# A change to a kernel

A Trainium2 kernel in raw Bass. Each change is traced through the code before it is run; then its result is given, and at the end why.

## The inputs

From the reference program:

~~~python
D_MODEL = 1024
BATCH = 1
SEQ = 256
DEPTH = 2
HEAD_DIM = 64
ROT_DIM = HEAD_DIM // 4
ROPE_THETA = 500000.0
ATTN_SCALE = HEAD_DIM ** -0.5
EPS = 1e-6
NEG_INF = -1e30
MOBA_HEADS = 8
FOX_HEADS = 8
MOBA_BLOCK = 256
MOBA_TOPK = 3
MOBA_Q_CHUNK = 64
FOX_Q_BLOCK = 128
A_W = MOBA_HEADS * HEAD_DIM
B_W = FOX_HEADS * HEAD_DIM
EVEN_COLS = 3 * A_W + 4 * B_W + FOX_HEADS
EVEN_MIX_WIDTH = A_W + B_W
SWA_Q_HEADS = 16
SWA_KV_HEADS = 2
SWA_WINDOW = 128
ODD_COLS = (SWA_Q_HEADS + 2 * SWA_KV_HEADS) * HEAD_DIM
ODD_MIX_WIDTH = SWA_Q_HEADS * HEAD_DIM
PEER_HEADS = 8
PEER_N_KEYS = 128
PEER_N_EXPERTS = PEER_N_KEYS * PEER_N_KEYS
PEER_TOPK = 16
PEER_QUERY_DIM = 128
PEER_TOKEN_CHUNK = 128
N_EVEN = (DEPTH + 1) // 2
N_ODD = DEPTH // 2
kernel_name = "hybrid_moba_fox_swa_peer"
_drawn_inputs = setup_inputs
def setup_inputs(seed: int = 0) -> dict:
    key = jax.random.key(seed)
    ks = jax.random.split(key, 20)
    f32 = jnp.float32
    def nrm(k, shape, scale):
        return jax.random.normal(k, shape, f32) * scale
    def gain(k, shape):
        return 1.0 + 0.05 * jax.random.normal(k, shape, f32)
    return {
        "x": jax.random.normal(ks[0], (BATCH, SEQ, D_MODEL), f32),
        "attn_norm": gain(ks[1], (DEPTH, D_MODEL)),
        "ffn_norm": gain(ks[2], (DEPTH, D_MODEL)),
        "ev_w_in": nrm(ks[3], (N_EVEN, D_MODEL, EVEN_COLS), D_MODEL ** -0.5),
        "ev_forget_bias": 2.0 + 0.1 * jax.random.normal(ks[4], (N_EVEN, FOX_HEADS), f32),
        "ev_q_norm_a": gain(ks[5], (N_EVEN, HEAD_DIM)),
        "ev_k_norm_a": gain(ks[6], (N_EVEN, HEAD_DIM)),
        "ev_q_norm_b": gain(ks[7], (N_EVEN, HEAD_DIM)),
        "ev_k_norm_b": gain(ks[8], (N_EVEN, HEAD_DIM)),
        "ev_w_out": nrm(ks[9], (N_EVEN, EVEN_MIX_WIDTH, D_MODEL), EVEN_MIX_WIDTH ** -0.5),
        "od_w_in": nrm(ks[10], (N_ODD, D_MODEL, ODD_COLS), D_MODEL ** -0.5),
        "od_q_norm": gain(ks[11], (N_ODD, HEAD_DIM)),
        "od_k_norm": gain(ks[12], (N_ODD, HEAD_DIM)),
        "od_sinks": nrm(ks[13], (N_ODD, SWA_Q_HEADS), 0.5),
        "od_w_out": nrm(ks[14], (N_ODD, ODD_MIX_WIDTH, D_MODEL), ODD_MIX_WIDTH ** -0.5),
        "peer_w_query": nrm(ks[15], (DEPTH, D_MODEL, PEER_HEADS * PEER_QUERY_DIM), D_MODEL ** -0.5),
        "peer_sub_keys": nrm(ks[16], (DEPTH, PEER_HEADS, 2, PEER_N_KEYS, PEER_QUERY_DIM // 2),
                             (PEER_QUERY_DIM // 2) ** -0.5),
        "peer_down": nrm(ks[17], (DEPTH, PEER_N_EXPERTS, D_MODEL), D_MODEL ** -0.5),
        "peer_up": nrm(ks[18], (DEPTH, PEER_N_EXPERTS, D_MODEL), 0.25),
    }
def setup_inputs(seed=0):
    import zlib
    import numpy as np
    out = dict(_drawn_inputs(seed))
    spreads = {}
    factors = {'ev_q_norm_a': 2.922,
     'ev_k_norm_a': 2.998,
     'ev_q_norm_b': 3.061,
     'ev_k_norm_b': 3.222,
     'od_q_norm': 4.161,
     'od_k_norm': 4.321,
     'od_sinks': 32.042}
    for name, (base, spread) in spreads.items():
        noise = np.random.default_rng([zlib.crc32(name.encode()), seed]).standard_normal(out[name].shape)
        drawn = base * np.exp(spread * noise) if base else spread * noise
        out[name] = __import__('jax').numpy.asarray(drawn.astype(out[name].dtype))
    for name, factor in factors.items():
        out[name] = (out[name] * factor).astype(out[name].dtype)
    return out
~~~

## The kernel

This version passes the check below. Parts that the changes do not touch are left out, as marked.

~~~python
from contextlib import ExitStack
import concourse.bass as bass
from concourse import mybir
ALU = mybir.AluOpType
ACT = mybir.ActivationFunctionType
F32 = mybir.dt.float32
BF16 = mybir.dt.bfloat16
U32 = mybir.dt.uint32
AX_X = mybir.AxisListType.X
P = 128
D = 1024
KT = D // P
HD = 64
HEADS = 16
EPS = 1e-6
NEG_INF = -1e30
BIG = 3.0e38
SCALE = HD ** -0.5
ROT = 8
CW = 512
PH = 8
TK = 16
NK = 128
EXPERTS = NK * NK
STAGES = [(0, 0), (0, 1), (1, 0), (1, 1)]
RING = 8
DIAGS = RING
WSLOTS = 2
AUGW = HD + 2
C_ID, C_M0, C_TRI, C_ONES, C_M1, C_COS, C_SIN, C_IOTA, C_EPS, C_END = 0, 128, 384, 512, 640, 896, 912, 928, 944, 945
CHUNKS = [[(CW * c, CW) for c in range(7)] + [(7 * CW, 8)], [(0, CW), (CW, CW), (2 * CW, 256)]]
UNITS = PH * TK // RING
AHEAD = 2
PIECE_CHUNKS = {"proj0": (0,), "proj1": (1,), "proj2": (2,)}
SIDE = [("proj", 1, c) for c in (6, 2, 5, 0)]
EARLY = SIDE[2:]
def schedule():
    steps = [("front", 0, "norm"), ("front", 0, "turn"), ("chunks", 0, (7, 0)), ("front", 1, "norm"),
             ("chunks", 0, (1,)), ("front", 0, "forget"), ("front", 1, "turn"), ("chunks", 0, (3,)),
             ("front", 0, "decay"), ("chunks", 0, (4, 2)), ("front", 0, "heads"), ("chunks", 0, (5, 6))]
    steps += [("front", 0, p) for p in ("attn", "out", "ffn", "wq0", "wq1", "topk0", "topk1", "gates0", "gates1")]
    steps += [("dots", 0), ("chunks", 1, (5, 0)), ("dots", 1), ("chunks", 1, (1, 3, 4, 7))]
    for s in range(4):
        steps.append(("open", s))
        if s == 0:
            own = ["topk2", "topk3 gates2", "topk4 gates3", "topk5 gates4", "topk6 gates5", "topk7 gates6", "gates7"]
            new = ["", "", "", "forget decay heads", "", "attn0", "attn1 attn2", "attn3", "out", "ffn wq0"]
        else:
            own = ["topk5 gates4", "topk6 gates5", "topk7 gates6", "gates7"]
            new = ["", "norm turn proj0", "proj1", "proj2", "heads attn0", "attn1", "attn2 attn3", "out", "", "ffn wq0"]
        new += ["topk0", "topk1 gates0", "wq1 topk2 gates1", "topk3 gates2", "topk4 gates3"]
        pieces = [[(s, p) for p in ps.split()] for ps in own] + [[] for _ in new[len(own):]]
        if s < 3:
            for at, ps in enumerate(new):
                pieces[at] += [(s + 1, p) for p in ps.split()]
        steps += [("front", f, p) for f, p in pieces.pop(0)]
        while not pieces[-1]:
            pieces.pop()
        at = 0
        for end, ps in enumerate(pieces, 1):
            if not ps:
                continue
            steps.append(("units", s, at, end))
            steps += [("front", f, p) for f, p in ps]
            at = end
        steps += [("units", s, at, UNITS - AHEAD)] * (at < UNITS - AHEAD) + [("close", s)]
    return steps
def companion(s, j):
    return (SIDE[j // KT], j % KT) if s == 0 else (None, None)
def next_scores(s, piece):
    return ({"topk0": 1, "topk3": 2, "topk4": 3} if s else {"topk2": 2, "topk4": 3}).get(piece)
def attn_heads(piece):
    return (0, HEADS) if piece == "attn" else (4 * int(piece[4]), 4 * int(piece[4]) + 4)
def head_span(l, c):
    if l == 0:
        return {0: (0, 8, 0), 1: (8, 8, 1), 3: (16, 8, 2), 4: (24, 8, 3)}.get(c)
    return ((0, 8, 0), (8, 8, 0), (16, 2, 1))[c]
def bank_uses():
    mm, tp, chunks = [], [], []
    def take(*uses):
        for use in uses:
            chunks.append(use)
            if use not in SIDE:
                mm.append(use)
    for step in SCHEDULE:
        if step[0] == "chunks":
            take(*[("proj", step[1], c) for c in step[2]])
        if step[0] == "open" and step[1] == 0:
            mm.append(("sc", 0, 1))
        if step[0] != "front":
            continue
        _, s, piece = step
        l = STAGES[s][0]
        if piece == "turn":
            tp += [("h1", s, i) for i in range(2)]
        elif piece in PIECE_CHUNKS:
# ... lines 97 to 112 left out
        elif piece in ("wq0", "wq1"):
# ... lines 114 to 119 left out
    return mm, tp, chunks
def chunk_places(chunks):
    places, rest = {}, 0
    for n, use in enumerate(chunks):
        if use in EARLY:
            places[use] = 4 + EARLY.index(use)
        elif use[1] == 0 or use in SIDE:
            places[use] = n % 4
        else:
            places[use] = 2 + rest % 2
            rest += 1
    return places
SCHEDULE = schedule()
def q_head(layer, j):
    return j if layer == 1 or j < 8 else 16 + j - 8
def k_head(layer, j):
    return 16 + j // 8 if layer == 1 else 8 + j if j < 8 else 24 + j - 8
def k_rows(layer, j):
    return HD if layer == 1 or j < 8 else AUGW
class Banks:
    def __init__(self, full, free, tensors, uses):
        self.full, self.free, self.tensors = full, free, tensors
        self.number = {u: n for n, u in enumerate(uses)}
    def bank(self, use):
        return self.tensors[self.number[use] % 2]
    def freed(self, use):
        return self.free[self.number[use] % 2]
    def wait_room(self, eng, use):
        n = self.number[use]
        if n >= 2:
            eng.wait_ge(self.free[n % 2], n // 2)
    def wait_full(self, eng, use):
        eng.wait_ge(self.full, self.number[use] + 1)
    def wait_evacuated(self, eng, use):
        n = self.number[use]
        eng.wait_ge(self.free[n % 2], n // 2 + 1)
def build(nc, x_in, consts, attn_norm, ffn_norm, w_in0, fbias, head_gains0, w_out0, w_in1,
          head_gains1, sinks, w_out1, w_query, keys_t, down, up, out):
    ctx = ExitStack()
    with ctx:
        def sb(name, shape, dt=F32):
            return ctx.enter_context(nc.sbuf_tensor(name, shape, dt))
        def sem(name):
            return ctx.enter_context(nc.semaphore(name))
# ... lines 164 to 167 left out
        ones = cst[:, C_ONES:C_ONES + P]
        iota = cst[:, C_IOTA:C_IOTA + TK]
        eps = cst[:, C_EPS:C_EPS + 1]
        down_rows = sb("down_rows", [P, RING, D])
# ... lines 172 to 178 left out
        weights = sb("weights", [P, WSLOTS, KT, CW])
        keys = sb("keys", [HD, 2 * PH, NK])
        raw = sb("raw", [P, 2 * D])
        squares = raw[:, 0:CW].rearrange("p (h d) -> p h d", d=HD)
        h_attn = raw[:, D:2 * D]
        h1_t = [h_ffn[:, 1, :].rearrange("p (a b) -> p a b", a=KT) if s == 1 else act_t for s in range(4)]
        attended = raw[:, 0:D]
        queries = raw[:, D:2 * D]
        aug = sb("aug", [P, 32, AUGW])
        q_t = sb("q_t", [AUGW, HEADS, P])
        k_t = sb("k_t", [AUGW, HEADS, 2 * P])
        v = sb("v", [P, 2, D])
        gate = sb("gate", [P, 2, CW])
        probs = sb("probs", [P, 2, 2 * P])
        onehot = probs[:, 0, :].rearrange("p (a b) -> p a b", a=TK)
        probs_t = sb("probs_t", [P, 2, 2 * P])
        ids = sb("ids", [P, 4 * PH * TK], U32)
        gates = sb("gates", [P, 4 * PH * TK])
        down_ids = sb("down_ids", [P, 2, RING], U32)
        up_ids = sb("up_ids", [P, 2, RING], U32)
        dots = sb("dots", [P, RING])
        gelus = sb("gelus", [P, RING])
        w_now = sb("w_now", [P, RING])
        g_heads = [sb("g_heads0", [P, 4, HD]), sb("g_heads1", [P, 2, HD])]
        sink = sb("sink", [P, HEADS])
        f_bias = sb("f_bias", [P, 8])
        sumsq = sb("sumsq", [P, 1])
# ... lines 206 to 211 left out
        neg_max = sb("neg_max", [P, HEADS])
        row_sum = sb("row_sum", [P, HEADS])
        sink_e = sb("sink_e", [P, HEADS])
        neg_sink = sb("neg_sink", [P, HEADS])
        top_v = sb("top_v", [P, 2, TK])
        top_i = sb("top_i", [P, 2, TK], U32)
        rest = sb("rest", [P, TK * TK])
        cand = sb("cand", [P, TK * TK])
        best_v = sb("best_v", [P, 2, TK])
        neg_best = sb("neg_best", [P, 2])
        best_i = sb("best_i", [P, TK], U32)
        top_if = sb("top_if", [P, 2, TK])
        half_i = sb("half_i", [P, TK], U32)
        half_f = sb("half_f", [P, TK])
        id_1 = sb("id_1", [P, TK])
        id_2 = sb("id_2", [P, TK])
        g_sum = sb("g_sum", [P, 2])
        def bank(name):
            return ctx.enter_context(nc.psum_tensor(name, [P, CW], F32))
        acc = [bank("acc0"), bank("acc1")]
        mm_banks = [bank("mm0"), bank("mm1")]
        tp_banks = [bank("tp0"), bank("tp1")]
        o_banks = [bank("o0"), bank("o1")]
        consts_in = sem("consts_in")
        x_in_sem = [sem("x_in0"), sem("x_in1")]
        attn_gain_in = sem("attn_gain_in")
        norms_in = sem("norms_in")
        small_in = sem("small_in")
# ... lines 240 to 254 left out
        ss2_ready, h2_ready = sem("ss2_ready"), sem("h2_ready")
        best_ready, gexp_ready, ids_ready = sem("best_ready"), sem("gexp_ready"), sem("ids_ready")
        down_in = [sem(f"down_in{i}") for i in range(RING)]
        up_in = [sem(f"up_in{i}") for i in range(RING)]
# ... lines 259 to 264 left out
        mm_uses, tp_uses, chunk_list = bank_uses()
        head_chunks = [u for u in chunk_list if u[0] == "proj" and head_span(STAGES[u[1]][0], u[2])]
        norm_no = {u: n for n, u in enumerate(head_chunks)}
        mm = Banks(mm_full, mm_free, mm_banks, mm_uses)
        tp = Banks(tp_full, tp_free, tp_banks, tp_uses)
# ... lines 270 to 274 left out
        chunk_at = halves[0:2] + [weights[:, 0], weights[:, 1]] + halves[2:4]
        def banks_of(use):
            return side if use in SIDE else mm
        def chunk_cols(use):
            kind, s, c = use
            return CHUNKS[STAGES[s][0]][c] if kind == "proj" else (CW * c, CW)
        def chunk_source(use):
            kind, s, c = use
            l = STAGES[s][0]
            a, w = chunk_cols(use)
            m = {"proj": (w_in0, w_in1), "out": (w_out0, w_out1), "wq": (w_query[0], w_query[1])}[kind][l]
            return m[:, a:a + w].rearrange("(kt p) n -> p kt n", p=P)
        def qk_group(s, g):
            l = STAGES[s][0]
            if g < 4:
                return [(q_head(l, j), j, k_rows(l, j)) for j in range(4 * g, 4 * g + 4)]
            if l == 0:
                return [(k_head(l, j), j, k_rows(l, j)) for j in range(4 * (g - 4), 4 * (g - 4) + 4)]
            return [(16 + i, i, HD) for i in range(2)]
        def v_cols(l, j):
            return slice(HD * j, HD * j + HD) if l == 0 else slice(HD * (j // 8), HD * (j // 8) + HD)
        def wait_residual(eng, s):
            for c in range(2):
                mm.wait_evacuated(eng, ("out", s, c))
        block = ctx.enter_context(nc.Block())
        @block.sync
        def _(sp):
            def layer_loads(l):
                sp.dma_start(gain_ffn[:, :], ffn_norm[l].partition_broadcast(P)).then_inc(norms_in, 16)
                sp.dma_start(keys[:, :, :], keys_t[:, l]).then_inc(keys_in, 16)
            def gain_load(l):
                sp.dma_start(gain_attn[:, :], attn_norm[l].partition_broadcast(P)).then_inc(attn_gain_in, 16)
            sp.dma_start(x[:, 0, :], x_in[0:P, :]).then_inc(x_in_sem[0], 16)
            gain_load(0)
            for use in chunk_list:
# ... lines 310 to 315 left out
                if number:
                    last = same_place[use][number - 1]
                    banks_of(last).wait_full(sp, last)
                w = chunk_cols(use)[1]
                sp.dma_start(chunk_at[place[use]][:, :, 0:w], chunk_source(use)).then_inc(weights_in[place[use]], 16)
# ... lines 321 to 329 left out
        def _(pool):
            def gather(table, rows, id_column, k, landed):
                pool.indirect_dma_start(
                    out=rows[:, k, :], out_offset=None, in_=table,
                    in_offset=bass.IndirectOffsetOnAxis(ap=id_column, axis=0)).then_inc(landed[k], 16)
            def slot(n, k, parity, table, rows, ids_now, staged, used, landed):
                if not (isinstance(n, int) and n <= 0):
                    pool.wait_ge(used, RING * n + k + 1 - RING)
                    pool.sem_inc(slots_claimed, 1)
                if k == 0:
                    nc.gpsimd.tensor_copy(ids_now[:, parity, :], ids[:, bass.ds(RING * n, RING)]).then_inc(staged, 1)
                    pool.wait_ge(staged, n + 1)
                    pool.sem_inc(slots_claimed, 1)
                gather(table, rows, ids_now[:, parity, k:k + 1], k, landed)
            def down_slot(n, k, parity):
                slot(n, k, parity, down, down_rows, down_ids, down_staged, dots_done, down_in)
            def up_slot(n, k, parity):
                slot(n, k, parity, up, up_rows, up_ids, up_staged, up_done, up_in)
            def head(g, last=False):
                if not last:
                    pool.wait_ge(ids_ready, g + 2)
                for half in range(2):
                    n = 2 * g + half
                    for k in range(RING):
                        if not last:
                            down_slot(n + AHEAD, k, half)
                        up_slot(n, k, half)
            mm.wait_full(pool, ("wq", 0, 1))
            pool.wait_ge(ids_ready, 1)
            for n in range(AHEAD):
                for k in range(RING):
# ... lines 361 to 367 left out
        def _(act):
            def evacuate(banks, use, dst, src):
                banks.wait_full(act, use)
                nc.scalar.copy(dst, src).then_inc(banks.freed(use), 1)
            def transposed(kind, s, dst=act_t):
                for i in range(2):
                    evacuate(tp, (kind, s, i), dst[:, 4 * i:4 * i + 4, :],
                             tp.bank((kind, s, i))[:, :].rearrange("p (a b) -> p a b", a=4))
            def projection(use):
# ... lines 377 to 391 left out
                elif c == 6:
                    banks.wait_full(act, use)
                    nc.scalar.activation(gate[:, t, :], b[:, :], ACT.Exp, scale=-1.0).then_inc(banks.freed(use), 1)
                if head_span(l, c):
                    a, n, _ = head_span(l, c)
# ... lines 397 to 401 left out
            def front(s, piece):
                l, t = STAGES[s]
                nkeys = (t + 1) * P
                if piece == "norm":
# ... lines 406 to 409 left out
                    if s == 1:
                        tp.wait_full(act, ("h1", 0, 1))
                    elif s:
                        tp.wait_full(act, ("pq", s - 1, 3))
# ... lines 414 to 423 left out
                elif piece == "forget":
# ... lines 425 to 427 left out
                    nc.scalar.activation(fz[:, t, 3, :], fz[:, t, 2, :], ACT.Ln, bias=1.0).then_inc(fln_ready, 1)
                elif piece == "heads":
                    if s:
                        mm.wait_full(act, ("sc", s - 1, 3))
                    for g in range(8 if l == 0 else 5):
                        heads = qk_group(s, g)
                        use = ("qk", s, g)
                        n, rows = len(heads), heads[0][2]
                        j = heads[0][1]
                        src = tp.bank(use)[0:rows, 0:n * P].rearrange("p (a b) -> p a b", a=n)
                        dst = q_t[0:rows, j:j + n, :] if g < 4 else k_t[0:rows, j:j + n, t * P:(t + 1) * P]
                        evacuate(tp, use, dst, src)
                elif piece.startswith("attn"):
                    first, end = attn_heads(piece)
                    def transposed_probs(j):
                        if j >= 2 or s:
                            act.wait_ge(pv_done, HEADS * s + j - 1)
                        evacuate(tp, ("PT", s, j), probs_t[:, j % 2, 0:nkeys], tp.bank(("PT", s, j))[:, 0:nkeys])
                        use, k = companion(s, j)
                        if k == KT - 1:
                            projection(use)
                    for j in range(first, end):
                        mm.wait_evacuated(act, ("S", s, j))
                        nc.scalar.activation(probs[:, j % 2, 0:nkeys], probs[:, j % 2, 0:nkeys], ACT.Exp,
                                             scale=-1.0, bias=neg_max[:, j:j + 1],
                                             accum_out=row_sum[:, j:j + 1]).then_inc(probs_ready, 1)
                        if j > first:
                            transposed_probs(j - 1)
                        if l == 1 and j % 8 == 7:
                            i = j // 8
                            act.wait_ge(sink_in_ready, 2 * t + i + 1)
                            nc.scalar.activation(sink_e[:, 8 * i:8 * i + 8], sink_e[:, 8 * i:8 * i + 8],
                                                 ACT.Exp).then_inc(sink_e_ready, 1)
                    transposed_probs(end - 1)
                elif piece == "out":
                    mm.wait_full(act, ("proj", s, (6, 7, 2, 2)[s]))
                    transposed("att", s)
                elif piece == "ffn":
                    wait_residual(act, s)
                    nc.scalar.activation(queries, x[:, t, :], ACT.Square, accum_out=sumsq[:, :]).then_inc(ss2_ready, 1)
                    act.wait_ge(ss2_ready, s + 1)
                    nc.scalar.activation(rms[:, :], sumsq[:, :], ACT.Sqrt, scale=1.0 / D, bias=eps).then_inc(rms2_ready, 1)
                    mm.wait_full(act, ("out", s, 1))
                    transposed("h2", s)
                elif piece in ("wq0", "wq1"):
                    c = int(piece[2])
                    evacuate(mm, ("wq", s, c), queries[:, CW * c:CW * c + CW], mm.bank(("wq", s, c))[:, :])
                    for g in (2 * c, 2 * c + 1):
# ... lines 476 to 482 left out
            def gelu(u):
                act.wait_ge(dots_done, RING * (u + 1))
                nc.scalar.activation(gelus[:, :], dots[:, :], ACT.Gelu).then_inc(gelu_done, 1)
            def unit(u, with_down=True):
                act.wait_ge(w_ready, u + 1)
                if not (isinstance(u, int) and u == 0):
                    act.wait_ge(diag_ready, RING * u)
                nc.scalar.copy(w_now[:, :], gates[:, bass.ds(RING * u, RING)]).then_inc(w_taken, 1)
                act.wait_ge(w_taken, u + 1)
                for k in range(RING):
                    if not (isinstance(u, int) and RING * u + k + 1 - DIAGS <= 0):
                        act.wait_ge(up_done, RING * u + k + 1 - DIAGS)
                    nc.scalar.activation(diags[:, k, :], ident, ACT.Copy, scale=w_now[:, k:k + 1]).then_inc(diag_ready, 1)
                if with_down:
                    gelu(u + AHEAD)
# ... lines 498 to 503 left out
            for step in SCHEDULE:
                if step[0] == "front":
                    front(*step[1:])
                elif step[0] == "chunks":
                    for c in step[2]:
                        projection(("proj", step[1], c))
                elif step[0] == "dots":
                    gelu(step[1])
# ... lines 512 to 522 left out
                elif step[0] == "close":
                    s = step[1]
                    for u in range(UNITS * (s + 1) - AHEAD, UNITS * (s + 1)):
                        unit(u, with_down=s < 3)
                    act.wait_ge(up_done, PH * TK * (s + 1))
                    for c in range(2):
                        nc.scalar.copy(x[:, STAGES[s][1], CW * c:CW * c + CW], acc[c][:, :]).then_inc(x_out_ready, 1)
        @block.tensor
        def _(pe):
            def transposes(kind, s, src):
                for i in range(2):
                    use = (kind, s, i)
                    tp.wait_room(pe, use)
                    for k in range(4):
                        last = nc.tensor.transpose(tp.bank(use)[:, k * P:(k + 1) * P],
                                                   src[:, (4 * i + k) * P:(4 * i + k + 1) * P], ident)
                    last.then_inc(tp_full, 1)
            def project(use, tiles=range(KT)):
                banks = banks_of(use)
                w = chunk_cols(use)[1]
                tokens = h1_t[use[1]] if use[0] == "proj" else act_t
                if tiles[0] == 0:
                    pe.wait_ge(weights_in[place[use]], 16 * (same_place[use].index(use) + 1))
                    banks.wait_room(pe, use)
                for k in tiles:
                    last = nc.tensor.matmul(banks.bank(use)[:, 0:w], tokens[:, k, :],
                                            chunk_at[place[use]][:, k, 0:w],
                                            start=(k == 0), stop=(k == KT - 1))
                if k == KT - 1:
                    last.then_inc(banks.full, 1)
            def key_scores(s, g):
                use = ("sc", s, g)
                tp.wait_evacuated(pe, ("pq", s, g))
                mm.wait_room(pe, use)
                for i in range(4):
                    last = nc.tensor.matmul(mm.bank(use)[:, i * NK:(i + 1) * NK], q_t[0:HD, 4 * g + i, :],
                                            keys[:, 4 * g + i, :], start=True, stop=True)
                last.then_inc(mm_full, 1)
            def front(s, piece):
                l, t = STAGES[s]
                nkeys = (t + 1) * P
                if piece == "turn":
                    pe.wait_ge(h1_ready, s + 1)
                    transposes("h1", s, h_attn)
                    for i in range(2):
                        tp.wait_evacuated(pe, ("h1", s, i))
                elif piece in PIECE_CHUNKS:
                    for c in PIECE_CHUNKS[piece]:
                        project(("proj", s, c))
                elif piece == "decay":
                    use = ("F", s)
                    pe.wait_ge(log_f_ready, s + 1)
                    mm.wait_room(pe, use)
                    if t:
                        nc.tensor.matmul(mm.bank(use)[:, 0:8], ones, log_f[:, 0, :], start=True, stop=False)
                    nc.tensor.matmul(mm.bank(use)[:, 0:8], tri, log_f[:, t, :], start=(t == 0),
                                     stop=True).then_inc(mm_full, 1)
                elif piece == "heads":
                    pe.wait_ge(aug_ready, s + 1)
                    for g in range(8 if l == 0 else 5):
                        use = ("qk", s, g)
                        tp.wait_room(pe, use)
                        for i, (place, _, rows) in enumerate(qk_group(s, g)):
                            last = nc.tensor.transpose(tp.bank(use)[0:rows, i * P:(i + 1) * P], aug[:, place, 0:rows], ident)
                        last.then_inc(tp_full, 1)
                elif piece.startswith("attn"):
# ... lines 589 to 591 left out
                    def scores(j):
                        use = ("S", s, j)
                        rows = k_rows(l, j)
                        mm.wait_room(pe, use)
                        kj = j if l == 0 else j // 8
                        nc.tensor.matmul(mm.bank(use)[:, 0:nkeys], q_t[0:rows, j, :], k_t[0:rows, kj, 0:nkeys],
                                         start=True, stop=True).then_inc(mm_full, 1)
                    def values(j):
                        use = ("PT", s, j)
                        tp.wait_evacuated(pe, use)
                        if j % 8 == 0 and s:
                            pe.wait_ge(o_free, 2 * (s - 1) + j // 8 + 1)
                        o = o_banks[j // 8][:, (j % 8) * HD:(j % 8 + 1) * HD]
                        for i in range(t + 1):
                            last = nc.tensor.matmul(o, probs_t[:, j % 2, i * P:(i + 1) * P], v[:, i, v_cols(l, j)],
                                                    start=(i == 0), stop=(i == t))
                        last.then_inc(pv_done, 1)
# ... lines 609 to 656 left out
            def residual(s):
                wait_residual(pe, s)
                if s:
                    pe.wait_ge(x_out_ready, 2 * s)
                else:
                    for use in EARLY:
                        side.wait_evacuated(pe, use)
                for c in range(2):
                    nc.tensor.matmul(acc[c][:, :], ident, x[:, STAGES[s][1], CW * c:CW * c + CW], start=True, stop=False,
                                     skip_group_check=True)
            def unit(u, last=False):
                for k in range(RING):
                    pe.wait_ge(diag_ready, RING * u + k + 1)
                    pe.wait_ge(up_in[k], 16 * (u + 1))
                    for c in range(2):
                        ins = nc.tensor.matmul(acc[c][:, :], diags[:, k, :], up_rows[:, k, CW * c:CW * c + CW],
                                               start=False, stop=(last and k == RING - 1), skip_group_check=True)
                    ins.then_inc(up_done, 1)
# ... lines 675 to 698 left out
        def _(dve):
            steps = [0]
            def tick(ins):
                steps[0] += 1
                return ins.then_inc(dve_step, 1)
            def settle():
                dve.wait_ge(dve_step, steps[0])
            def link(ins):
                tick(ins)
                settle()
            def norm(x_t, gain, dst):
                link(nc.vector.reciprocal(rstd[:, :], rms[:, :]))
                return nc.vector.scalar_tensor_tensor(dst, x_t, rstd[:, 0:1], gain[:, :], ALU.mult, ALU.mult)
            def top16(values, place_v, place_i, scratch):
                link(nc.vector.max(place_v[:, 0:8], values))
                tick(nc.vector.max_index(place_i[:, 0:8], place_v[:, 0:8], values))
                link(nc.vector.match_replace(scratch, place_v[:, 0:8], values, -BIG))
                link(nc.vector.max(place_v[:, 8:16], scratch))
                return nc.vector.max_index(place_i[:, 8:16], place_v[:, 8:16], scratch)
            def projection(use):
                _, s, c = use
                l = STAGES[s][0]
                if head_span(l, c):
                    a, n, gain = head_span(l, c)
                    dve.wait_ge(squares_ready, norm_no[use] + 1)
                    nc.vector.tensor_reduce(head_ss[:, 0:n], squares[:, 0:n, :], AX_X, ALU.add).then_inc(head_ss_ready, 1)
                    dve.wait_ge(head_rms_ready, norm_no[use] + 1)
                    link(nc.vector.reciprocal(head_ss[:, 0:n], head_ss[:, 0:n]))
                    heads = aug[:, a:a + n, 0:HD]
                    link(nc.vector.tensor_tensor(heads, heads, head_ss[:, 0:n].unsqueeze(2).to_broadcast([P, n, HD]), ALU.mult))
                    link(nc.vector.tensor_tensor(heads, heads, g_heads[l][:, gain:gain + 1, :].to_broadcast([P, n, HD]), ALU.mult))
                if (l, c) != (0, 7):
                    return
                mm.wait_full(dve, use)
                nc.vector.tensor_tensor(fz[:, STAGES[s][1], 0, :], mm.bank(use)[:, 0:8], f_bias[:, :],
                                        ALU.add).then_inc(mm.freed(use), 1)
                mm.wait_evacuated(dve, use)
            def front(s, piece):
                l, t = STAGES[s]
                nkeys = (t + 1) * P
                if piece == "norm":
                    dve.wait_ge(rms1_ready, s + 1)
                    dve.wait_ge(attn_gain_in, 16 * (l + 1))
                    norm(x[:, t, :], gain_attn, h_attn).then_inc(h1_ready, 1)
                    if s == 0:
                        dve.wait_ge(small_in, 4 * 16)
                        for g in (g_heads[0][:, 0, :], g_heads[0][:, 2, :], g_heads[1][:, 0, :]):
                            link(nc.vector.tensor_scalar(g, g, SCALE, None, ALU.mult))
                        link(nc.vector.tensor_scalar(neg_sink[:, :], sink[:, :], -1.0, None, ALU.mult))
                elif piece in PIECE_CHUNKS:
                    for c in PIECE_CHUNKS[piece]:
                        projection(("proj", s, c))
                elif piece == "forget":
                    z, neg, low = fz[:, t, 0, :], fz[:, t, 1, :], fz[:, t, 0, :]
                    link(nc.vector.tensor_scalar(neg, z, -1.0, None, ALU.mult))
                    nc.vector.tensor_tensor(neg, z, neg, ALU.min).then_inc(fz_ready, 1)
                    link(nc.vector.tensor_scalar(low, z, 0.0, None, ALU.min))
                    dve.wait_ge(fln_ready, s + 1)
                    nc.vector.tensor_tensor(log_f[:, t, :], low, fz[:, t, 3, :], ALU.subtract).then_inc(log_f_ready, 1)
                elif piece == "decay":
                    use = ("F", s)
                    mm.wait_full(dve, use)
                    f = mm.bank(use)[:, 0:8].unsqueeze(2)
                    nc.vector.tensor_copy(aug[:, 16:24, HD:HD + 1], f)
                    nc.vector.tensor_scalar(aug[:, 24:32, HD + 1:HD + 2], f, -1.0, None, ALU.mult).then_inc(mm.freed(use), 1)
                    nc.vector.memset(aug[:, 16:24, HD + 1:HD + 2], 1.0)
                    nc.vector.memset(aug[:, 24:32, HD:HD + 1], 1.0)
                elif piece == "heads":
                    n = 16 if l == 0 else 18
                    cos = cst[:, C_COS + ROT * t:C_COS + ROT * (t + 1)].unsqueeze(1).to_broadcast([P, n, ROT])
                    sin = cst[:, C_SIN + ROT * t:C_SIN + ROT * (t + 1)].unsqueeze(1).to_broadcast([P, n, ROT])
                    x1, x2 = aug[:, 0:n, 0:ROT], aug[:, 0:n, ROT:2 * ROT]
                    for i, (a, b) in enumerate(((x1, cos), (x2, sin), (x2, cos), (x1, sin))):
                        tick(nc.vector.tensor_tensor(rope_tmp[:, i, 0:n, :], a, b, ALU.mult))
                    settle()
                    nc.vector.tensor_tensor(x1, rope_tmp[:, 0, 0:n, :], rope_tmp[:, 1, 0:n, :], ALU.subtract)
                    nc.vector.tensor_tensor(x2, rope_tmp[:, 2, 0:n, :], rope_tmp[:, 3, 0:n, :],
                                            ALU.add).then_inc(aug_ready, 1)
                elif piece.startswith("attn"):
                    first, end = attn_heads(piece)
                    mask = masks[l][:, 2 * P - nkeys:2 * P]
                    for j in range(first, end):
                        use = ("S", s, j)
                        mm.wait_full(dve, use)
                        if j >= 2:
                            tp.wait_full(dve, ("PT", s, j - 2))
                        nc.vector.tensor_tensor_reduce(
                            out=probs[:, j % 2, 0:nkeys], in0=mm.bank(use)[:, 0:nkeys], in1=mask, scale=-1.0,
                            scalar=neg_sink[:, j:j + 1] if l == 1 else BIG, op0=ALU.add, op1=ALU.min,
                            accum_out=neg_max[:, j:j + 1]).then_inc(mm.freed(use), 1)
                        if j % 8 == 7:
                            i = j // 8
                            heads = slice(8 * i, 8 * i + 8)
                            if l == 1:
                                for i2 in (j - 1, j):
                                    mm.wait_evacuated(dve, ("S", s, i2))
                                nc.vector.tensor_tensor(sink_e[:, heads], sink[:, heads], neg_max[:, heads],
                                                        ALU.add).then_inc(sink_in_ready, 1)
                                dve.wait_ge(sink_e_ready, 2 * t + i + 1)
                                dve.wait_ge(probs_ready, HEADS * s + j + 1)
                                link(nc.vector.tensor_tensor(row_sum[:, heads], row_sum[:, heads], sink_e[:, heads], ALU.add))
                            dve.wait_ge(probs_ready, HEADS * s + j + 1)
                            link(nc.vector.reciprocal(row_sum[:, heads], row_sum[:, heads]))
                        if l == 0 and j == 8:
                            banks_of(("proj", s, 6)).wait_evacuated(dve, ("proj", s, 6))
                            link(nc.vector.tensor_scalar(gate[:, t, :], gate[:, t, :], 1.0, None, ALU.add))
                            link(nc.vector.reciprocal(gate[:, t, :], gate[:, t, :]))
                elif piece == "out":
                    for i in range(2):
                        dve.wait_ge(pv_done, HEADS * s + 8 * (i + 1))
                        heads = slice(8 * i, 8 * i + 8)
                        o = attended[:, CW * i:CW * i + CW].rearrange("p (h d) -> p h d", d=HD)
                        ins = nc.vector.tensor_tensor(
                            o, o_banks[i][:, :].rearrange("p (h d) -> p h d", d=HD),
                            row_sum[:, heads].unsqueeze(2).to_broadcast([P, 8, HD]), ALU.mult)
                        ins.then_inc(o_free, 1)
                    if l == 0:
                        dve.wait_ge(o_free, 2 * s + 2)
                        nc.vector.tensor_tensor(attended[:, CW:2 * CW], attended[:, CW:2 * CW], gate[:, t, :],
                                                ALU.mult).then_inc(gated, 1)
                    for c in range(2):
                        use = ("out", s, c)
                        mm.wait_full(dve, use)
                        xc = x[:, t, CW * c:CW * c + CW]
                        nc.vector.tensor_tensor(xc, xc, mm.bank(use)[:, :], ALU.add).then_inc(mm.freed(use), 1)
                elif piece == "ffn":
                    dve.wait_ge(rms2_ready, s + 1)
                    dve.wait_ge(norms_in, 16 * (l + 1))
                    norm(x[:, t, :], gain_ffn, h_ffn[:, s % 2, :]).then_inc(h2_ready, 1)
                elif piece.startswith("topk"):
                    h = int(piece[4])
                    use = ("sc", s, h // 2)
                    mm.wait_full(dve, use)
                    for i in range(2):
                        first = (2 * (h % 2) + i) * NK
                        last = top16(mm.bank(use)[:, first:first + NK], top_v[:, i, :], top_i[:, i, :], rest[:, 0:NK])
                        if h % 2 and i:
                            last.then_inc(mm.freed(use), 1)
                            mm.wait_evacuated(dve, use)
                        else:
                            tick(last)
                    settle()
                    tick(nc.vector.tensor_copy(top_if[:, :, :], top_i[:, :, :]))
                    link(nc.vector.tensor_tensor(
                        cand[:, :].rearrange("p (a b) -> p a b", a=TK),
                        top_v[:, 0, :].unsqueeze(2).to_broadcast([P, TK, TK]),
                        top_v[:, 1, :].unsqueeze(1).to_broadcast([P, TK, TK]), ALU.add))
                    link(top16(cand[:, :], best_v[:, h % 2, :], best_i[:, :], rest[:, :]))
                    nc.vector.tensor_scalar(neg_best[:, h % 2:h % 2 + 1], best_v[:, h % 2, 0:1], -1.0, None, ALU.mult).then_inc(best_ready, 1)
                    for half, (dst, op, by) in enumerate(((id_1, ALU.logical_shift_right, 4), (id_2, ALU.bitwise_and, 15))):
                        link(nc.vector.tensor_single_scalar(half_i[:, :], best_i[:, :], by, op))
                        link(nc.vector.tensor_copy(half_f[:, :], half_i[:, :]))
                        link(nc.vector.tensor_tensor(onehot, half_f[:, :].unsqueeze(2).to_broadcast([P, TK, TK]),
                                                     iota.unsqueeze(1).to_broadcast([P, TK, TK]), ALU.is_equal))
                        names = top_if[:, half, :].unsqueeze(1).to_broadcast([P, TK, TK])
                        link(nc.vector.tensor_tensor(onehot, onehot, names, ALU.mult))
                        link(nc.vector.tensor_reduce(dst[:, :], onehot, AX_X, ALU.add))
                    link(nc.vector.tensor_scalar(id_1[:, :], id_1[:, :], float(NK), float(l * EXPERTS), ALU.mult, ALU.add))
                    link(nc.vector.tensor_tensor(id_1[:, :], id_1[:, :], id_2[:, :], ALU.add))
                    at = TK * (PH * s + h)
                    nc.vector.tensor_copy(ids[:, at:at + TK], id_1[:, :]).then_inc(ids_ready, 1)
                elif piece.startswith("gates"):
                    h = int(piece[5])
                    at = TK * (PH * s + h)
                    total = g_sum[:, h % 2:h % 2 + 1]
                    dve.wait_ge(gexp_ready, PH * s + h + 1)
                    link(nc.vector.reciprocal(total, total))
                    link(nc.vector.tensor_scalar(gates[:, at:at + TK], best_v[:, h % 2, :], total, None, ALU.mult))
            def unit(u, s):
                for k in range(RING):
                    dve.wait_ge(down_in[k], 16 * (u + 1))
                    nc.vector.scalar_tensor_tensor(
                        down_rows[:, k, :], down_rows[:, k, :], 1.0, h_ffn[:, s % 2, :], ALU.mult, ALU.mult,
                        accum_out=dots[:, k:k + 1]).then_inc(dots_done, 1)
                dve.wait_ge(gelu_done, u + 1)
                now = gates[:, bass.ds(RING * u, RING)]
                nc.vector.tensor_tensor(now, gelus[:, :], now, ALU.mult).then_inc(w_ready, 1)
            dve.wait_ge(consts_in, 16)
            for step in SCHEDULE:
                if step[0] == "front":
                    front(*step[1:])
                elif step[0] == "chunks":
                    for c in step[2]:
                        projection(("proj", step[1], c))
                elif step[0] == "dots":
                    unit(step[1], 0)
                elif step[0] == "units":
                    s, a, b = step[1:]
                    a, b = UNITS * s + a + AHEAD, UNITS * s + b + AHEAD
                    if b - a > 1:
                        with dve.Fori(a, b) as u:
                            unit(u, s)
                    else:
                        unit(a, s)
                elif step[0] == "close" and step[1] < 3:
                    for u in range(AHEAD):
                        unit(UNITS * (step[1] + 1) + u, step[1] + 1)
def kernel(x, attn_norm, ffn_norm, ev_w_in, ev_forget_bias, ev_q_norm_a, ev_k_norm_a,
# ... lines 897 to 930 left out
    args = [nc.dram_tensor(k, v.shape, mybir.dt.from_np(v.dtype), kind="ExternalInput").ap() for k, v in arrays.items()]
    args.append(nc.dram_tensor("out", (2 * P, D), F32, kind="ExternalOutput").ap())
# ... lines 933 to 936 left out
~~~

## The check

Each version is built for the chip and then run in the instruction-level simulator with its race detector on. The run must end, and the outputs must be finite and agree with the reference within bounds. A version can fail by a data race, a semaphore race, a deadlock, NaN or inf, wrong values, a read of memory that it has not written, or a refusal by the build. The simulator fills memory that was never written with NaN and refuses most reads of bytes that still belong to an earlier tile.

## Change 1, to the kernel above

~~~diff
--- before.py
+++ after.py
@@ -36,23 +36,25 @@
 EARLY = SIDE[2:]
 def schedule():
     steps = [("front", 0, "norm"), ("front", 0, "turn"), ("chunks", 0, (7, 0)), ("front", 1, "norm"),
-             ("chunks", 0, (1,)), ("front", 0, "forget"), ("front", 1, "turn"), ("chunks", 0, (3,)),
-             ("front", 0, "decay"), ("chunks", 0, (4, 2)), ("front", 0, "heads"), ("chunks", 0, (5, 6))]
+             ("chunks", 0, (1,)), ("front", 1, "turn"), ("front", 0, "forget"), ("chunks", 0, (3,)),
+             ("front", 0, "decay"), ("chunks", 0, (4, 2)), ("front", 0, "heads"), ("chunks", 0, (6,)),
+             ("front", 0, "gate"), ("chunks", 0, (5,))]
     steps += [("front", 0, p) for p in ("attn", "out", "ffn", "wq0", "wq1", "topk0", "topk1", "gates0", "gates1")]
     steps += [("dots", 0), ("chunks", 1, (5, 0)), ("dots", 1), ("chunks", 1, (1, 3, 4, 7))]
     for s in range(4):
         steps.append(("open", s))
         if s == 0:
             own = ["topk2", "topk3 gates2", "topk4 gates3", "topk5 gates4", "topk6 gates5", "topk7 gates6", "gates7"]
-            new = ["", "", "", "forget decay heads", "", "attn0", "attn1 attn2", "attn3", "out", "ffn wq0"]
+            new = ["", "", "forget", "gate", "decay heads", "attn0", "attn1", "attn2 attn3", "out", "ffn wq0"]
         else:
             own = ["topk5 gates4", "topk6 gates5", "topk7 gates6", "gates7"]
-            new = ["", "norm turn proj0", "proj1", "proj2", "heads attn0", "attn1", "attn2 attn3", "out", "", "ffn wq0"]
+            new = ["norm", "turn proj0", "proj1", "proj2", "heads attn0", "attn1", "attn2 attn3", "out", "", "ffn wq0"]
         new += ["topk0", "topk1 gates0", "wq1 topk2 gates1", "topk3 gates2", "topk4 gates3"]
         pieces = [[(s, p) for p in ps.split()] for ps in own] + [[] for _ in new[len(own):]]
         if s < 3:
             for at, ps in enumerate(new):
-                pieces[at] += [(s + 1, p) for p in ps.split()]
+                ahead = [(s + 1, p) for p in ps.split() if p in ("norm", "forget", "decay", "heads")]
+                pieces[at] = ahead + pieces[at] + [(s + 1, p) for p in ps.split() if (s + 1, p) not in ahead]
         steps += [("front", f, p) for f, p in pieces.pop(0)]
         while not pieces[-1]:
             pieces.pop()
@@ -190,7 +192,7 @@
         v = sb("v", [P, 2, D])
         gate = sb("gate", [P, 2, CW])
         probs = sb("probs", [P, 2, 2 * P])
-        onehot = probs[:, 0, :].rearrange("p (a b) -> p a b", a=TK)
+        onehot = probs[:, :, :].rearrange("p h (a b) -> p h a b", a=TK)
         probs_t = sb("probs_t", [P, 2, 2 * P])
         ids = sb("ids", [P, 4 * PH * TK], U32)
         gates = sb("gates", [P, 4 * PH * TK])
@@ -221,10 +223,10 @@
         neg_best = sb("neg_best", [P, 2])
         best_i = sb("best_i", [P, TK], U32)
         top_if = sb("top_if", [P, 2, TK])
-        half_i = sb("half_i", [P, TK], U32)
-        half_f = sb("half_f", [P, TK])
-        id_1 = sb("id_1", [P, TK])
-        id_2 = sb("id_2", [P, TK])
+        half_i = sb("half_i", [P, 2, TK], U32)
+        half_f = sb("half_f", [P, 2, TK])
+        chosen = sb("chosen", [P, 2, TK])
+        id_f = sb("id_f", [P, TK])
         g_sum = sb("g_sum", [P, 2])
         def bank(name):
             return ctx.enter_context(nc.psum_tensor(name, [P, CW], F32))
@@ -460,7 +462,7 @@
                                                  ACT.Exp).then_inc(sink_e_ready, 1)
                     transposed_probs(end - 1)
                 elif piece == "out":
-                    mm.wait_full(act, ("proj", s, (6, 7, 2, 2)[s]))
+                    mm.wait_full(act, ("proj", s, (5, 7, 2, 2)[s]))
                     transposed("att", s)
                 elif piece == "ffn":
                     wait_residual(act, s)
@@ -544,6 +546,9 @@
                 if tiles[0] == 0:
                     pe.wait_ge(weights_in[place[use]], 16 * (same_place[use].index(use) + 1))
                     banks.wait_room(pe, use)
+                    if use[0] == "proj":
+                        for i in range(2):
+                            tp.wait_evacuated(pe, ("h1", use[1], i))
                 for k in tiles:
                     last = nc.tensor.matmul(banks.bank(use)[:, 0:w], tokens[:, k, :],
                                             chunk_at[place[use]][:, k, 0:w],
@@ -564,8 +569,6 @@
                 if piece == "turn":
                     pe.wait_ge(h1_ready, s + 1)
                     transposes("h1", s, h_attn)
-                    for i in range(2):
-                        tp.wait_evacuated(pe, ("h1", s, i))
                 elif piece in PIECE_CHUNKS:
                     for c in PIECE_CHUNKS[piece]:
                         project(("proj", s, c))
@@ -774,6 +777,10 @@
                     nc.vector.tensor_tensor(x1, rope_tmp[:, 0, 0:n, :], rope_tmp[:, 1, 0:n, :], ALU.subtract)
                     nc.vector.tensor_tensor(x2, rope_tmp[:, 2, 0:n, :], rope_tmp[:, 3, 0:n, :],
                                             ALU.add).then_inc(aug_ready, 1)
+                elif piece == "gate":
+                    banks_of(("proj", s, 6)).wait_evacuated(dve, ("proj", s, 6))
+                    link(nc.vector.tensor_scalar(gate[:, t, :], gate[:, t, :], 1.0, None, ALU.add))
+                    link(nc.vector.reciprocal(gate[:, t, :], gate[:, t, :]))
                 elif piece.startswith("attn"):
                     first, end = attn_heads(piece)
                     mask = masks[l][:, 2 * P - nkeys:2 * P]
@@ -799,10 +806,6 @@
                                 link(nc.vector.tensor_tensor(row_sum[:, heads], row_sum[:, heads], sink_e[:, heads], ALU.add))
                             dve.wait_ge(probs_ready, HEADS * s + j + 1)
                             link(nc.vector.reciprocal(row_sum[:, heads], row_sum[:, heads]))
-                        if l == 0 and j == 8:
-                            banks_of(("proj", s, 6)).wait_evacuated(dve, ("proj", s, 6))
-                            link(nc.vector.tensor_scalar(gate[:, t, :], gate[:, t, :], 1.0, None, ALU.add))
-                            link(nc.vector.reciprocal(gate[:, t, :], gate[:, t, :]))
                 elif piece == "out":
                     for i in range(2):
                         dve.wait_ge(pv_done, HEADS * s + 8 * (i + 1))
@@ -845,18 +848,20 @@
                         top_v[:, 1, :].unsqueeze(1).to_broadcast([P, TK, TK]), ALU.add))
                     link(top16(cand[:, :], best_v[:, h % 2, :], best_i[:, :], rest[:, :]))
                     nc.vector.tensor_scalar(neg_best[:, h % 2:h % 2 + 1], best_v[:, h % 2, 0:1], -1.0, None, ALU.mult).then_inc(best_ready, 1)
-                    for half, (dst, op, by) in enumerate(((id_1, ALU.logical_shift_right, 4), (id_2, ALU.bitwise_and, 15))):
-                        link(nc.vector.tensor_single_scalar(half_i[:, :], best_i[:, :], by, op))
-                        link(nc.vector.tensor_copy(half_f[:, :], half_i[:, :]))
-                        link(nc.vector.tensor_tensor(onehot, half_f[:, :].unsqueeze(2).to_broadcast([P, TK, TK]),
-                                                     iota.unsqueeze(1).to_broadcast([P, TK, TK]), ALU.is_equal))
-                        names = top_if[:, half, :].unsqueeze(1).to_broadcast([P, TK, TK])
-                        link(nc.vector.tensor_tensor(onehot, onehot, names, ALU.mult))
-                        link(nc.vector.tensor_reduce(dst[:, :], onehot, AX_X, ALU.add))
-                    link(nc.vector.tensor_scalar(id_1[:, :], id_1[:, :], float(NK), float(l * EXPERTS), ALU.mult, ALU.add))
-                    link(nc.vector.tensor_tensor(id_1[:, :], id_1[:, :], id_2[:, :], ALU.add))
+                    tick(nc.vector.tensor_single_scalar(half_i[:, 0, :], best_i[:, :], 4, ALU.logical_shift_right))
+                    link(nc.vector.tensor_single_scalar(half_i[:, 1, :], best_i[:, :], 15, ALU.bitwise_and))
+                    link(nc.vector.tensor_copy(half_f[:, :, :], half_i[:, :, :]))
+                    flat = onehot.rearrange("p h a b -> p (h a) b")
+                    link(nc.vector.tensor_tensor(
+                        flat, half_f[:, :, :].rearrange("p h a -> p (h a)").unsqueeze(2).to_broadcast([P, 2 * TK, TK]),
+                        iota.unsqueeze(1).to_broadcast([P, 2 * TK, TK]), ALU.is_equal))
+                    link(nc.vector.tensor_tensor(
+                        onehot, onehot, top_if[:, :, :].unsqueeze(2).to_broadcast([P, 2, TK, TK]), ALU.mult))
+                    link(nc.vector.tensor_reduce(chosen[:, :, :].rearrange("p h a -> p (h a)"), flat, AX_X, ALU.add))
+                    link(nc.vector.tensor_scalar(id_f[:, :], chosen[:, 0, :], float(NK), float(l * EXPERTS), ALU.mult, ALU.add))
+                    link(nc.vector.tensor_tensor(id_f[:, :], id_f[:, :], chosen[:, 1, :], ALU.add))
                     at = TK * (PH * s + h)
-                    nc.vector.tensor_copy(ids[:, at:at + TK], id_1[:, :]).then_inc(ids_ready, 1)
+                    nc.vector.tensor_copy(ids[:, at:at + TK], id_f[:, :]).then_inc(ids_ready, 1)
                 elif piece.startswith("gates"):
                     h = int(piece[5])
                     at = TK * (PH * s + h)
~~~

### Trace

1. The hunks in order.
 - `schedule`: front 1 "turn" now precedes front 0 "forget". Chunks (5, 6) become (6), "gate", (5). The `new` lists move norm, forget, decay, heads and attn2, and add gate. Norm, forget, decay and heads go ahead of the own pieces.
 - `onehot`: 256 columns of `probs` become both halves, shape [P,2,16,16].
 - `half_i` and `half_f` double; `chosen` and `id_f` replace `id_1` and `id_2`.
 - ACT "out": the awaited chunk for s=0 goes from 6 to 5.
 - PE `project`: gains waits on the h1 evacuations; "turn" loses them.
 - DVE: a new piece "gate" replaces the block at `l == 0 and j == 8`.
 - DVE topk: both halves are worked in one pass.

2. Schedule lengths. Both `new` lists still hold 10 + 5 = 15 entries. After `pieces.pop(0)` 14 remain, so `end` reaches 14 = UNITS - AHEAD (16 - 2), and no unit is lost or repeated. For s=3 nothing is added and the empties are trimmed. `(s + 1, p) not in ahead` keeps each piece exactly once.

3. Does "gate" fall into another engine's branch? `"gate".startswith("gates")` is false, and the printed ACT and PE branches test other names. On DVE, `piece == "gate"` stands in the elif chain before "gates". Some branches of `bank_uses`, ACT and PE are left out and are not guessed at.

4. Gate data. For s=0, ACT's Exp of chunk 6 writes `gate[:, 0, :]` and increments `banks.freed`. DVE "gate" then waits `wait_evacuated(dve, ("proj", s, 6))`. Can that hang? PE reaches chunk 6 after "heads", which needs `aug_ready`, and DVE issues that before "gate". ACT evacuates the qk groups and then chunk 6. PE's chunk 6 needs a bank freed two uses earlier by an ACT evacuation, also earlier in ACT's order. No cycle. For s=1, chunk 6 is in SIDE and is evacuated during attention 0, long before index 3 of stage 0's units. Both DVE operations are `link`ed, so the multiply in "out" reads settled values. Stages 2 and 3 have l=1 and use no gate.

5. The removed wait in "turn". Who needed it? Readers of the transposed h1 are the `project` calls with `use[0] == "proj"`, and these now wait on `("h1", use[1], i)` when `tiles[0] == 0`. A companion projection by single tiles waits at its tile 0, and later tiles follow on PE. Chunks (0,3), (0,4) and onward read `act_t`, which turn 1 does not write, since `h1_t[1]` is `h_ffn[:, 1, :]`. The tp banks are protected by `wait_room`. This closes.

6. Turn 1 before forget 0. Order on ACT: chunk (0,1), turn 1 evacuations, forget 0. Turn 1 needs PE's transposes, which need `h1_ready` 2 from DVE norm 1, issued before DVE forget. DVE forget waits `fln_ready` from ACT, whose turn work depends only on PE. F still takes its mm bank at "decay". No cycle.

7. ACT's "out" wait at s=0. It guards `act_t` against the att transposes while PE still reads h1. The last stage 0 projection is now chunk 5, and `(5, 7, 2, 2)[0]` names it. The full count is cumulative, so chunk 6 is covered too.

8. Chunk 5 is now last before the scores. With two mm banks, S(0,0) and S(0,1) wait for the banks of 6 and 5 to be freed. Heads from 8 read the second half of v, so those reads follow the evacuation even apart from the waits in the omitted PE lines.

9. Norm moved to index 0, directly after "open". `h_attn` is the same memory as `queries`. ACT waits `tp.wait_full(act, ("pq", s - 1, 3))`, so PE has finished the query transposes before DVE, ordered by `rms1_ready`, overwrites. Nothing rewrites raw[:, D:2D] between index 0 and turn at index 1: topk5, gates4, the unit between, topk6 and gates5 touch other buffers.
 The input x comes from ACT's `close` copies two stages back in STAGES terms: norm 2 reads x[:, 0], written at close 0, immediately before. The lines that wait for it are partly left out. The only printed units between close and norm in the old order waited on `up_done` of the previous stage, which precedes `x_out_ready`, but also on `w_taken` from ACT's own copy, issued after close's copies. So the old order gave a printed protection that the move removes, and norm now rests on the left-out lines.

10. Can DVE hang at this early norm? It needs ACT past close(s-1), which needs `up_done` 128*s. PE's last unit needs Pool's up slots, interleaved with down slots up to unit 16s+1. Those need `dots_done` from DVE's close units, issued before norm. Pool's wait `ids_ready` 8s+1 is met by topk0, done in the previous stage. DVE's unit 16s+1 needs gelu 16s+1, issued by ACT's last close unit. It flows.

11. Ahead pieces in stage 0. Index 2: forget 1 before topk4; fz was filled by chunk (1,7) earlier. Index 4: decay and heads before topk6. F(1) comes two mm uses after sc(0,2), whose bank topk5 frees at index 3, earlier on DVE. ACT heads waits sc(0,3) full; PE issues that around topk4 at index 2, after topk3 freed sc(0,1). So `q_t` is not overwritten while key scores read it. PE has run units 0..3 by then and DVE through unit 5; Pool's up slot 3 needs only unit 2's `up_done`. No cycle.
 For s>=1, proj1 at index 2 needs the bank of sc(s,3), freed by topk7, which stands before proj1 in the same entry.

12. `onehot` on the second half of `probs`: could PE or ACT still use it? In stage 0 the own topk7 is at index 5 ahead of attn0, which is not an ahead piece. For s>=1 topk7 is at index 2 and attn0 at 4. The next stage's topk0 follows "out", where DVE waited `pv_done` for all 16 heads. PV follows the PT evacuation, hence the transposes reading both halves. In the other direction, attn's first writes to both halves are on DVE after the linked reduce. No overlap.

13. The merged topk arithmetic. `half_i[:, 0]` is ticked and `half_i[:, 1]` linked, so settle covers both before the copy. `best_i` was settled by `link(top16(...))`. Shapes: `flat` merges h (step 256) and a (step 16, count 16) into 32 rows of step 16; `half_f` gives 32 values; iota broadcasts to [P,32,16]. `top_if` as [P,2,1,16] broadcasts to [P,2,16,16], so half h picks names of half h. The reduce gives 32 values, row 0 times 128 plus l*EXPERTS, plus row 1. This equals the old formula.

14. Operand legality. The multiply has three free dimensions beside the partition. The Trainium skill (DVE scalar operands) gives tensor_tensor three 3-D patterns, and the SBUF page carries the partition count apart from the step pairs. Three therefore fit. All operands start at partition 0, so the two-quadrant hang does not arise. Space grows by 192 bytes per partition, which is small.

15. Weighing. No fault was found. The riskiest new access is the write to `probs[:, 1, :]` by topk, closed by DVE's `pv_done` wait in "out" and by topk7 preceding attn0. Remaining doubt lies in the omitted waits of ACT norm and PE attention. The forecast is a pass.

Verdict before the run: it passes the check (chance of passing: 85 in 100).

### Result

The version passed the check.

## Why change 1 passed

A near version deadlocked:

~~~text
DeadlockException: Deadlock detected!
simulate(): machine quiescent with 36 timeline(s) still parked — deadlock:
  core 0 I-1012: parked on SemWait { wait: SyncWait { sync_type: semaphore, id: 119, ant_name: Some("tp_full"), wait_mode: sem_ge_imm, wait_value: Some(37), wait_reg: None }, receive_overhead_ns: 8 }
  core 0 I-3272: parked on SemWait { wait: SyncWait { sync_type: semaphore, id: 115, ant_name: Some("mm_free1"), wait_mode: sem_ge_imm, wait_value: Some(18), wait_reg: None }, receive_overhead_ns: 29 }
[cut]
~~~

From that version to this one:

~~~diff
--- before.py
+++ after.py
@@ -46,5 +46,5 @@
         if s == 0:
             own = ["topk2", "topk3 gates2", "topk4 gates3", "topk5 gates4", "topk6 gates5", "topk7 gates6", "gates7"]
-            new = ["", "", "forget", "decay heads", "gate", "attn0", "attn1", "attn2 attn3", "out", "ffn wq0"]
+            new = ["", "", "forget", "gate", "decay heads", "attn0", "attn1", "attn2 attn3", "out", "ffn wq0"]
         else:
             own = ["topk5 gates4", "topk6 gates5", "topk7 gates6", "gates7"]
~~~

The tightest place is the pair "decay heads" in stage 0's `new` list. The changed line `pieces[at] = ahead + pieces[at] + ...` puts decay before the own piece of its index. PE's decay matmul calls `mm.wait_room`, so it needs the bank used two uses earlier, that of ("sc", 0, 2). DVE frees that bank in topk5, at index 3. This version holds decay at index 4, so topk5 comes first on DVE.

In the near version "decay heads" stood at index 3, ahead of topk5. DVE waited in decay for F to be full, PE waited for the bank, and the release lay behind DVE's own wait.

The message fits a recount, though it names no use. In mm order, 34 uses precede ("sc", 0, 1); ("sc", 0, 2) is number 35, ("sc", 0, 3) number 36 and F(1) number 37. So F(1) waits for `mm_free1` at 37 // 2 = 18. `tp_full` 37 is likely ACT waiting for the first ("qk", 1, ...), since stage 0 and the early turn make 36 tp uses. Part of `bank_uses` is left out, so where F and the score banks are taken is inferred; the value 18 agrees.

The deciding rule comes from the code: on an in-order engine, a bank's release must precede any wait that needs it.

The trace in hindsight. Step 11 decided it: "F(1) comes two mm uses after sc(0,2), whose bank topk5 frees at index 3, earlier on DVE". The near version's deadlock is that same order broken. Step 15 ranked the second half of `probs` as riskiest instead, while the neighbouring version fails on the bank order.

Step 3 and part of step 9 rest on left-out lines and say so; step 11 also rests on the unseen order in `bank_uses`, without saying it. The pass settles the doubts about ACT's norm waits and PE's attention lines for the simulator only; a chip run is not run.

To carry over. When a piece that needs a rotating PSUM bank is moved earlier in a shared schedule, number the bank uses and check that the engine which releases the use two before it issues that release before any wait that needs the new use.
